# # Placement of the gate activations in the attention schedule

A Trainium2 kernel in raw Bass, reviewed for correctness before it was run.

## The reference

~~~python
import jax
import jax.numpy as jnp
from jax import lax
import numpy as np
D_MODEL = 1024
BATCH = 1
SEQ = 2048
DEPTH = 1
DEC_BATCH = 8
DEC_SEQ = 8
PAST_LEN = 2048
PAGE_SIZE = 128
HEAD_DIM = 64
A_HEADS = 6
A_WIDTH = A_HEADS * HEAD_DIM
DILATED = ((128, 1), (512, 4), (2048, 16))
MAX_WINDOW = 2048
BAND_BLOCK = 128
LRU_BLOCKS = 6
LRU_BLOCK_DIM = 64
LRU_WIDTH = LRU_BLOCKS * LRU_BLOCK_DIM
CONV_W = 4
LRU_C = 8.0
C_HEADS = 6
C_KDIM = 128
C_VDIM = 64
C_KWIDTH = C_HEADS * C_KDIM
C_VWIDTH = C_HEADS * C_VDIM
C_CHUNK = 64
MIX_WIDTH = A_WIDTH + LRU_WIDTH + C_VWIDTH
SPLIT_SIZES = (A_WIDTH, A_WIDTH, A_WIDTH, A_WIDTH, LRU_WIDTH, LRU_WIDTH, C_KWIDTH, C_KWIDTH, C_VWIDTH, C_VWIDTH)
IN_WIDTH = sum(SPLIT_SIZES)
RMS_EPS = 1e-6
kernel_name = 'hybrid_dilated_rglru_hgrn2_step'
def rmsnorm(x, g):
    xf = x.astype(jnp.float32)
    y = xf * lax.rsqrt(jnp.mean(xf * xf, axis=-1, keepdims=True) + RMS_EPS)
    return (y * g.astype(jnp.float32)).astype(x.dtype)
def split_columns(z):
    parts, start = [], 0
    for size in SPLIT_SIZES:
        parts.append(z[..., start:start + size])
        start += size
    return parts
def dilated_branch_prompt(q, k, v, window, dilation):
    b, s, h, dh = q.shape
    n_back = window // dilation
    m = s // dilation
    nb = -(-m // BAND_BLOCK)
    mp = nb * BAND_BLOCK
    def to_blocks(t):
        t = t.reshape(b, m, dilation, h, dh).transpose(0, 2, 1, 3, 4)
        t = jnp.pad(t, ((0, 0), (0, 0), (0, mp - m), (0, 0), (0, 0)))
        return t.reshape(b, dilation, nb, BAND_BLOCK, h, dh)
    def band(t):
        prev = jnp.pad(t, ((0, 0), (0, 0), (1, 0), (0, 0), (0, 0), (0, 0)))[:, :, :-1]
        return jnp.concatenate([prev, t], axis=3)
    qb = to_blocks(q)
    kband = band(to_blocks(k))
    vband = band(to_blocks(v))
    scores = jnp.einsum('brnqhd,brnkhd->brnhqk', qb, kband,
                        preferred_element_type=jnp.float32) * (dh ** -0.5)
    qi = jnp.arange(BAND_BLOCK)[:, None]
    ki = jnp.arange(2 * BAND_BLOCK)[None, :]
    dist = BAND_BLOCK + qi - ki
    blk = jnp.arange(nb)[:, None, None]
    valid = (dist >= 0) & (dist <= n_back) & ((blk > 0) | (ki >= BAND_BLOCK))
    scores = jnp.where(valid[:, None], scores, -jnp.inf)
    mx = jnp.max(scores, axis=-1, keepdims=True)
    p = jnp.exp(scores - mx)
    l = jnp.sum(p, axis=-1, keepdims=True)
    o = jnp.einsum('brnhqk,brnkhd->brnqhd', p, vband.astype(jnp.float32)) / jnp.swapaxes(l, 3, 4)
    lse = jnp.swapaxes((mx + jnp.log(l))[..., 0], 3, 4)
    def from_blocks(t):
        t = t.reshape(b, dilation, mp, *t.shape[4:])[:, :, :m]
        t = jnp.moveaxis(t, 1, 2)
        return t.reshape(b, s, *t.shape[3:])
    return from_blocks(o), from_blocks(lse)
def dilated_branch_sample(q, k_all, v_all, window, dilation, n_buf):
    t_len, dh = q.shape[1], q.shape[-1]
    n_back = window // dilation
    idx = n_buf + jnp.arange(t_len)[:, None] - dilation * jnp.arange(n_back + 1)[None, :]
    valid = idx >= 0
    idx = jnp.maximum(idx, 0)
    kg = jnp.take(k_all, idx, axis=1)
    vg = jnp.take(v_all, idx, axis=1)
    scores = jnp.einsum('bthd,btnhd->bthn', q, kg, preferred_element_type=jnp.float32) * (dh ** -0.5)
    scores = jnp.where(valid[:, None, :], scores, -jnp.inf)
    mx = jnp.max(scores, axis=-1, keepdims=True)
    p = jnp.exp(scores - mx)
    l = jnp.sum(p, axis=-1, keepdims=True)
    o = jnp.einsum('bthn,btnhd->bthd', p, vg.astype(jnp.float32)) / l
    return o, (mx + jnp.log(l))[..., 0]
def combine_by_denominator(branches):
    outs = jnp.stack([o for o, _ in branches], axis=0)
    lses = jnp.stack([l for _, l in branches], axis=0)
    wts = jax.nn.softmax(lses, axis=0)
    return jnp.sum(wts[..., None] * outs, axis=0)
def causal_conv(x_pad, conv_w, conv_b):
    s = x_pad.shape[1] - (CONV_W - 1)
    out = conv_b
    for j in range(CONV_W):
        out = out + x_pad[:, j:j + s] * conv_w[j]
    return out
def rg_lru(xc, h0, w_a, b_a, w_x, b_x, lam):
    bsz, s, _ = xc.shape
    xb = xc.reshape(bsz, s, LRU_BLOCKS, LRU_BLOCK_DIM)
    r = jax.nn.sigmoid(jnp.einsum('bshi,hij->bshj', xb, w_a).reshape(bsz, s, LRU_WIDTH).astype(jnp.float32)
                       + b_a.astype(jnp.float32))
    i = jax.nn.sigmoid(jnp.einsum('bshi,hij->bshj', xb, w_x).reshape(bsz, s, LRU_WIDTH).astype(jnp.float32)
                       + b_x.astype(jnp.float32))
    log_a = -LRU_C * r * jax.nn.softplus(-lam.astype(jnp.float32))
    a = jnp.exp(log_a)
    u = jnp.sqrt(-jnp.expm1(2.0 * log_a)) * (i * xc.astype(jnp.float32))
    def combine(e1, e2):
        a1, b1 = e1
        a2, b2 = e2
        return a1 * a2, a2 * b1 + b2
    a_cum, u_cum = lax.associative_scan(combine, (a, u), axis=1)
    h = a_cum * h0.astype(jnp.float32)[:, None] + u_cum
    return h, h[:, -1]
def hgrn2(q, k, v, logf, s0):
    bsz, s = q.shape[:2]
    L = min(C_CHUNK, s)
    nc = -(-s // L)
    pad = nc * L - s
    def chunks(t):
        t = jnp.pad(t, ((0, 0), (0, pad), (0, 0), (0, 0)))
        return t.reshape(bsz, nc, L, *t.shape[2:]).transpose(1, 0, 3, 2, 4)
    qc, kc, vc, fc = chunks(q), chunks(k), chunks(v), chunks(logf)
    causal = jnp.tril(jnp.ones((L, L), dtype=bool))
    def step(state, inp):
        qt, kt, vt, ft = inp
        bcum = jnp.cumsum(ft, axis=2)
        o_inter = jnp.einsum('bhld,bhdv->bhlv', qt * jnp.exp(bcum), state)
        diff = bcum[:, :, :, None, :] - bcum[:, :, None, :, :]
        decay = jnp.exp(jnp.where(causal[:, :, None], diff, -jnp.inf))
        attn = jnp.einsum('bhtd,bhtsd,bhsd->bhts', qt, decay, kt)
        o = o_inter + jnp.einsum('bhts,bhsv->bhtv', attn, vt)
        blast = bcum[:, :, -1:]
        new_state = (jnp.exp(blast[:, :, 0])[..., None] * state
                     + jnp.einsum('bhsd,bhsv->bhdv', kt * jnp.exp(blast - bcum), vt))
        return new_state, o
    s_fin, o = lax.scan(step, s0.astype(jnp.float32), (qc, kc, vc, fc))
    o = o.transpose(1, 0, 3, 2, 4).reshape(bsz, nc * L, C_HEADS, C_VDIM)[:, :s]
    return o, s_fin
def hybrid_layer(x, kv_buf, conv_buf, h0, s0, lb, norm_g, w_in, conv_w, conv_b,
                 w_a, b_a, w_x, b_x, lam, c_norm_g, w_out):
    bsz, s, _ = x.shape
    h = rmsnorm(x, norm_g)
    z = h @ w_in
    qa, ka, va, ga, xb, gb, qc, fc, ic, gc = split_columns(z)
    qa = qa.reshape(bsz, s, A_HEADS, HEAD_DIM)
    ka = ka.reshape(bsz, s, A_HEADS, HEAD_DIM)
    va = va.reshape(bsz, s, A_HEADS, HEAD_DIM)
    if kv_buf is None:
        branches = [dilated_branch_prompt(qa, ka, va, w, r) for (w, r) in DILATED]
        keep = min(MAX_WINDOW, s)
        k_state, v_state = ka[:, s - keep:], va[:, s - keep:]
    else:
        k_buf, v_buf = kv_buf
        n_buf = k_buf.shape[1]
        k_all = jnp.concatenate([k_buf.astype(ka.dtype), ka], axis=1)
        v_all = jnp.concatenate([v_buf.astype(va.dtype), va], axis=1)
        branches = [dilated_branch_sample(qa, k_all, v_all, w, r, n_buf) for (w, r) in DILATED]
        k_state, v_state = ka, va
    o_a = combine_by_denominator(branches).reshape(bsz, s, A_WIDTH) * jax.nn.silu(ga.astype(jnp.float32))
    x_pad = jnp.concatenate([conv_buf.astype(xb.dtype), xb], axis=1)
    xc = causal_conv(x_pad, conv_w, conv_b)
    hb, h_last = rg_lru(xc, h0, w_a, b_a, w_x, b_x, lam)
    o_b = hb * jax.nn.silu(gb.astype(jnp.float32))
    conv_state = x_pad[:, -(CONV_W - 1):]
    q = jax.nn.silu(qc.astype(jnp.float32)).reshape(bsz, s, C_HEADS, C_KDIM) * (C_KDIM ** -0.5)
    lbh = lb.reshape(C_HEADS, C_KDIM)
    g = lbh + (1.0 - lbh) * jax.nn.sigmoid(fc.astype(jnp.float32)).reshape(bsz, s, C_HEADS, C_KDIM)
    v = ic.astype(jnp.float32).reshape(bsz, s, C_HEADS, C_VDIM)
    oc, s_fin = hgrn2(q, 1.0 - g, v, jnp.log(g), s0)
    oc = oc * lax.rsqrt(jnp.mean(oc * oc, axis=-1, keepdims=True) + RMS_EPS)
    oc = (oc * c_norm_g.astype(jnp.float32).reshape(C_HEADS, C_VDIM)).reshape(bsz, s, C_VWIDTH)
    o_c = oc * jax.nn.silu(gc.astype(jnp.float32))
    mixed = jnp.concatenate([o_a, o_b, o_c], axis=-1).astype(x.dtype)
    y = x + mixed @ w_out
    return y, (k_state, v_state, conv_state, h_last, s_fin)
def setup_inputs(seed: int = 0) -> dict:
    key = jax.random.key(seed)
    ks = jax.random.split(key, 20)
    f32 = jnp.float32
    w_buf = min(MAX_WINDOW, PAST_LEN)
    nrm = lambda k, shape: jax.random.normal(k, shape, dtype=f32)
    return {
        'x_prompt': nrm(ks[0], (BATCH, SEQ, D_MODEL)),
        'x_sample': nrm(ks[1], (DEC_BATCH, DEC_SEQ, D_MODEL)),
        'cache_k_win': nrm(ks[2], (DEPTH, DEC_BATCH, w_buf, A_HEADS, HEAD_DIM)),
        'cache_v_win': nrm(ks[3], (DEPTH, DEC_BATCH, w_buf, A_HEADS, HEAD_DIM)),
        'state_conv': 0.5 * nrm(ks[4], (DEPTH, DEC_BATCH, CONV_W - 1, LRU_WIDTH)),
        'state_lru': 0.5 * nrm(ks[5], (DEPTH, DEC_BATCH, LRU_WIDTH)),
        'state_hgrn': 0.3 * nrm(ks[6], (DEPTH, DEC_BATCH, C_HEADS, C_KDIM, C_VDIM)),
        'norm_g': 1.0 + 0.02 * nrm(ks[7], (DEPTH, D_MODEL)),
        'w_in': nrm(ks[8], (DEPTH, D_MODEL, IN_WIDTH)) * D_MODEL ** -0.5,
        'conv_w': nrm(ks[9], (DEPTH, CONV_W, LRU_WIDTH)) * CONV_W ** -0.5,
        'conv_b': 0.01 * nrm(ks[10], (DEPTH, LRU_WIDTH)),
        'lru_w_a': nrm(ks[11], (DEPTH, LRU_BLOCKS, LRU_BLOCK_DIM, LRU_BLOCK_DIM)) * LRU_BLOCK_DIM ** -0.5,
        'lru_b_a': 0.01 * nrm(ks[12], (DEPTH, LRU_WIDTH)),
        'lru_w_x': nrm(ks[13], (DEPTH, LRU_BLOCKS, LRU_BLOCK_DIM, LRU_BLOCK_DIM)) * LRU_BLOCK_DIM ** -0.5,
        'lru_b_x': 0.01 * nrm(ks[14], (DEPTH, LRU_WIDTH)),
        'lru_lambda': jax.random.uniform(ks[15], (DEPTH, LRU_WIDTH), dtype=f32, minval=4.3, maxval=9.0),
        'hgrn_lb_logits': 0.1 * nrm(ks[16], (DEPTH, C_KWIDTH)),
        'hgrn_norm_g': 1.0 + 0.02 * nrm(ks[17], (DEPTH, C_VWIDTH)),
        'w_out': nrm(ks[18], (DEPTH, MIX_WIDTH, D_MODEL)) * MIX_WIDTH ** -0.5,
        'final_norm_g': 1.0 + 0.02 * nrm(ks[19], (D_MODEL,)),
    }
def reference(x_prompt, x_sample, cache_k_win, cache_v_win, state_conv, state_lru, state_hgrn,
              norm_g, w_in, conv_w, conv_b, lru_w_a, lru_b_a, lru_w_x, lru_b_x, lru_lambda,
              hgrn_lb_logits, hgrn_norm_g, w_out, final_norm_g):
    lb_w = jax.nn.softmax(hgrn_lb_logits.astype(jnp.float32), axis=0)
    lb_all = jnp.cumsum(lb_w, axis=0) - lb_w[0]
    bp = x_prompt.shape[0]
    xp, xs = x_prompt, x_sample
    sp, ss = [], []
    for l in range(DEPTH):
        lw = (norm_g[l], w_in[l], conv_w[l], conv_b[l], lru_w_a[l], lru_b_a[l], lru_w_x[l], lru_b_x[l],
              lru_lambda[l], hgrn_norm_g[l], w_out[l])
        xp, st_p = hybrid_layer(
            xp, None,
            jnp.zeros((bp, CONV_W - 1, LRU_WIDTH), dtype=xp.dtype),
            jnp.zeros((bp, LRU_WIDTH), dtype=jnp.float32),
            jnp.zeros((bp, C_HEADS, C_KDIM, C_VDIM), dtype=jnp.float32),
            lb_all[l], *lw)
        xs, st_s = hybrid_layer(
            xs, (cache_k_win[l], cache_v_win[l]), state_conv[l], state_lru[l], state_hgrn[l],
            lb_all[l], *lw)
        sp.append(st_p)
        ss.append(st_s)
    y_prompt = rmsnorm(xp, final_norm_g)
    y_sample = rmsnorm(xs, final_norm_g)
    k_win_prompt = jnp.stack([t[0] for t in sp])
    v_win_prompt = jnp.stack([t[1] for t in sp])
    k_win_sample = jnp.stack([t[0] for t in ss])
    v_win_sample = jnp.stack([t[1] for t in ss])
    conv_prompt = jnp.stack([t[2] for t in sp])
    conv_sample = jnp.stack([t[2] for t in ss])
    lru_prompt = jnp.stack([t[3] for t in sp])
    lru_sample = jnp.stack([t[3] for t in ss])
    hgrn_prompt = jnp.stack([t[4] for t in sp])
    hgrn_sample = jnp.stack([t[4] for t in ss])
    return (y_prompt, y_sample, k_win_prompt, v_win_prompt, k_win_sample, v_win_sample,
            conv_prompt, conv_sample, lru_prompt, lru_sample, hgrn_prompt, hgrn_sample)
_drawn_inputs = setup_inputs
def setup_inputs(seed=0):
    import zlib
    import numpy as np
    out = dict(_drawn_inputs(seed))
    spreads = {}
    factors = {'state_hgrn': 4.867,
     'lru_b_a': 21.791,
     'lru_b_x': 23.594,
     'hgrn_norm_g': 25.771,
     'final_norm_g': 8.0,
     'cache_k_win': 6.073,
     'cache_v_win': 4.733}
    for name, (base, spread) in spreads.items():
        noise = np.random.default_rng([zlib.crc32(name.encode()), seed]).standard_normal(out[name].shape)
        drawn = base * np.exp(spread * noise) if base else spread * noise
        out[name] = jnp.asarray(drawn.astype(out[name].dtype))
    for name, factor in factors.items():
        out[name] = (out[name] * factor).astype(out[name].dtype)
    return out
~~~

## The kernel before

This version passed the check below.

Parts that the change does not touch are left out, as marked.

~~~python
from contextlib import ExitStack, contextmanager
import itertools
import numpy as np
import concourse.bass as bass
from concourse import mybir
F32 = mybir.dt.float32
F32R = mybir.dt.float32r
I32 = mybir.dt.int32
ALU = mybir.AluOpType
ACT = mybir.ActivationFunctionType
AX_X = mybir.AxisListType.X
P = 128
D = 1024
KD = D // P
SEQ = 2048
NB, NT = 8, 8
NS = NB * NT
T = SEQ + NS
NTILE = SEQ // P
EPS = 1e-6
HD = 64
NH = 6
AW = NH * HD
WIN = 2048
IN_W = 4608
NF = 21
ZQ, ZK, ZGA, ZQC, ZFC = 0, 3, 6, 9, 15
TK, TV, TIC, TGC = 0, AW, 2 * AW, 3 * AW
TCOLS = 4 * AW
NEG = -1.0e30
BASE = 1
DILATED = ((128, 1), (512, 4), (2048, 16))
SCALE = HD ** -0.5
NC = DILATED[1][1]
# ... lines 35 to 60 left out
FG = ((0, 512), (512, 384), (896, 384), (1280, 384), (1664, 448))
NFG = len(FG)
FW = FG[0][1]
TAIL = SEQ - FG[-1][0]
ZCH = [(kind, c) for kind in "qa" for c in range(3)]
FORDER = ([(kind, c) for c in range(3) for kind in "xg"] + [("k", c) for c in range(3)]
          + [s for h in range(NH) for s in (("f", h), ("c", h), ZCH[h])])
CK, CT = FORDER.index(("k", 0)), FORDER.index(("f", 0))
NFC = len(FORDER)
FCOL = {"q": 0, "k": 384, "a": 1152, "x": 1536, "g": 1920, "c": 2304, "f": 3072}
ZROW = {"q": ZQ, "k": ZK, "a": ZGA, "c": ZQC, "f": ZFC}
TGRP = ((3840, TIC), (4224, TGC), (768, TV))
TTILES = [(j * P, P) for j in range(NTILE)] + [(SEQ, NS)]
XTILES = len(TTILES)
NLRU = 3 * NFG
NHG = NH * NFG
HALVES = (64, 32, 16, 8, 4, 2, 1)
NL = len(HALVES)
HPLAN = {0: [("hp6", 2), ("hm0", 1), ("hm1", 1)],
# ... lines 80 to 199 left out
def front(nc, sem, io, con, zf, zt, mab, mt):
    NC3 = AW // P
    XPAD = 3 + SEQ
    PROWS, OROWS = NB * 3 + NB + 4 + 4, NB * 3 + 3 + 1 + NB
# ... lines 204 to 207 left out
    with ExitStack() as ctx:
        def sb(name, shape, dt=F32):
            return ctx.enter_context(nc.sbuf_tensor("f_" + name, shape, dt))
# ... lines 211 to 213 left out
        NR = 2
# ... lines 215 to 224 left out
        NX, NN = 5, 3
# ... lines 226 to 245 left out
        RING = 9
# ... lines 247 to 254 left out
        bank = [ctx.enter_context(nc.psum_tensor(f"f_bank{b}", [P, 512], F32)) for b in range(3)]
        tps = [ctx.enter_context(nc.psum_tensor(f"f_tps{b}", [P, 512], F32)) for b in range(4)]
        op = ctx.enter_context(nc.psum_tensor("f_op", [P, 512], F32))
# ... lines 258 to 274 left out
        S = {n: sem("f_" + n) for n in names}
# ... lines 276 to 280 left out
        RT = 5
        t_raw = lambda k: w_raw[:, (k % RT) * AW:(k % RT + 1) * AW]
        blk = lambda t, k: t[:, k * AW:(k + 1) * AW]
        KPACK = [(m * 4, min(m * 4 + 4, XTILES)) for m in range((XTILES + 3) // 4)]
        NKP = len(KPACK)
        TFIRST = (0, CK, None)
# ... lines 287 to 470 left out
        def _(pool):
            G = nc.gpsimd
# ... lines 473 to 549 left out
        def _(act):
            A = nc.scalar.activation
# ... lines 552 to 727 left out
        def _(dve):
            V = nc.vector
# ... lines 730 to 1033 left out
                    mm = nc.tensor.matmul(lp[x % 2][:, cols], left[:, cols], right[:, cols], start=True, stop=True)
                mm.then_inc(S["pairs"], 1)
            def outputs(v):
                h, g, t0, n, nt, first = unit(v)
                pe.wait_ge(S["taken"], BASE + (NL + 1) * (v + 1))
                pe.wait_ge(S["s_new"], BASE + states_through(v))
                pe.wait_ge(S["qd_ready"], BASE + v + 1)
                if v == 0:
                    pe.wait_ge(S["gc_out"], BASE + XTILES)
                else:
                    pe.wait_ge(S["normed_o"], BASE + v)
                for j in range(nt):
                    out, cols = op[:, j * HD:(j + 1) * HD], slice(j * P, (j + 1) * P)
                    k = first + j
                    mm = nc.tensor.matmul(out, attn[:, cols], v3(vv)[:, j, :], start=True, stop=k == 0)
                    if k:
                        mm = nc.tensor.matmul(out, qd[:, cols], state[k % RING], start=False, stop=True)
                mm.then_inc(S["o_sum"], 1)
            for s in sched:
                kind, a, b = s
                if kind == "v":
                    if a == 0:
                        pe.wait_ge(S["g_row"], BASE + 16)
                        mm = nc.tensor.transpose(bank[2][:, 384:384 + KD], grow, con["ident"][:KD, :KD])
                    else:
                        pe.wait_ge(S["par_in"], BASE + 16 * 9)
                        pe.wait_ge(S["p_copied"], BASE + 1)
                        nc.tensor.matmul(gnorm, con["one"][HD:HD + 1, :], nrow, start=True, stop=True)
                        nc.tensor.transpose(bank[2][:, 400:400 + NH], lrow, con["ident"][:NH, :NH])
                        for c in range(NC3):
                            mm = nc.tensor.transpose(bank[2][:, c * PROWS:(c + 1) * PROWS], prow[:, c * P:(c + 1) * P],
                                                     con["ident"][:PROWS, :PROWS])
                    mm.then_inc(S["p_turned"], 1)
                elif kind == "s":
                    pe.wait_ge(S["states"], BASE + 1)
                    for c in range(NC3):
                        mm = nc.tensor.transpose(tps[2][:OROWS, c * P:(c + 1) * P], ocol[:, c, :], con["ident"][:, :])
                    mm.then_inc(S["s_turned"], 1)
                elif kind == "r":
                    turn(a)
                elif kind == "e":
                    product(("p", a, b), 0, KD // 2)
                elif kind == "p":
                    product(s, KD // 2 if a >= CT else 0, KD)
                elif kind == "t":
                    tile_product(s)
                elif kind == "l" and a < NLRU:
                    n = FG[a % NFG][1]
                    pe.wait_ge(S["conv"], BASE + a + 1)
                    if a == 0:
                        pe.wait_ge(S["w_gate"], BASE + 16 * 4)
                    if a >= 2:
                        pe.wait_ge(S["gates"], BASE + 2 * (a - 1))
                    for k in range(2):
                        nc.tensor.matmul(tps[2 * (a % 2) + k][:, :n], wbd[:, k, a // NFG, :], xc[a % 2][:, :n], start=True,
                                         stop=True).then_inc(S["gate_sum"], 1)
                elif kind == "k":
                    pe.wait_ge(S["z_out"], BASE + z_count[("p", CK + a, NFG - 1)])
                    for m, (j0, j1) in enumerate(KPACK):
                        w = NKP * a + m
                        if w >= 4:
                            pe.wait_ge(S["k_copied"], BASE + w - 3)
                        elif w == 2:
                            pe.wait_ge(S["s_copied"], BASE + 1)
                        for j in range(j0, j1):
                            t0, n = TTILES[j]
                            mm = nc.tensor.transpose(tps[w % 4][:n, (j - j0) * P:(j - j0 + 1) * P], kf[a % 2][:, t0:t0 + n], con["ident"][:, :])
                        mm.then_inc(S["k_turned"], 1)
                elif kind == "hpd":
                    pe.wait_ge(S["gated"], BASE + a + 1)
                    pe.wait_ge(S["c_out"], BASE + a + 1)
                    pairs(a, 0, key, fq)
                elif kind[:2] == "hp":
                    l = int(kind[2])
                    i = NL * a + l
                    pe.wait_ge(S["xlev"], BASE + i + 1)
                    pairs(a, 1 + l, lev[i % 3], lev[i % 3])
                elif kind == "hk":
                    nt = unit(a)[4]
                    pe.wait_ge(S["exp_l"], BASE + a + 1)
                    pe.wait_ge(S["kd_copied"], BASE + a)
                    for j in range(nt):
                        mm = nc.tensor.transpose(kp[:, j * P:(j + 1) * P], kd[:, j * P:(j + 1) * P], con["ident"][:, :])
                    mm.then_inc(S["kd_turned"], 1)
                elif kind == "hu":
                    nt = unit(a)[4]
                    pe.wait_ge(S["kd_copied"], BASE + a + 1)
                    pe.wait_ge(S["v_in"], BASE + 16 * (a + 1))
                    if a:
                        pe.wait_ge(S["s_new"], BASE + states_through(a - 1))
                    for j in range(nt):
                        mm = nc.tensor.matmul(up[:, j * HD:(j + 1) * HD], kdt[:, j * P:(j + 1) * P], v3(vv)[:, j, :], start=True, stop=True)
                    mm.then_inc(S["u_sum"], 1)
                elif kind == "ho":
                    outputs(a)
def multiplicity_mask(V, link, d, low, cnt, out):
    V_ts, V_stt = V.tensor_scalar, V.scalar_tensor_tensor
    (w1, r1), (w2, r2), (w3, r3) = DILATED
    link(V_ts(low, d, r2 - 1, None, ALU.bitwise_and))
    link(V_ts(out, low, 0.0, None, ALU.is_equal))
    link(V_stt(out=out, in0=d, scalar=float(w2), in1=out, op0=ALU.is_le, op1=ALU.mult))
    link(V_stt(out=out, in0=d, scalar=float(w1), in1=out, op0=ALU.is_le, op1=ALU.add))
    link(V_ts(low, d, r3 - 1, None, ALU.bitwise_and))
    link(V_ts(cnt, low, 0.0, None, ALU.is_equal))
    link(V_stt(out=cnt, in0=d, scalar=float(w3), in1=cnt, op0=ALU.is_le, op1=ALU.mult))
    link(V.tensor_tensor(cnt, cnt, out, ALU.add))
    link(V_stt(out=cnt, in0=d, scalar=0.0, in1=cnt, op0=ALU.is_ge, op1=ALU.mult))
    link(V_ts(out, cnt, 0.0, NEG, ALU.is_equal, ALU.mult))
    for k in (2, 3):
        link(V_ts(low.bitcast(F32), cnt, float(k), float(np.log(k)) / SCALE, ALU.is_equal, ALU.mult))
        link(V.tensor_tensor(out, out, low.bitcast(F32), ALU.add))
CLS = SEQ // NC
SB = CLS // P
QR = P // NC
LEAD = 11
def class_masks(V, link, near_d, far_d, low, cnt, near, far):
    (w1, _), (w2, r2), (w3, r3) = DILATED
    link(V.tensor_scalar(near, near_d, 0.0, NEG, ALU.is_lt, ALU.mult))
    link(V.tensor_scalar(cnt[:, 0:2 * P], near_d, float(w1), NEG, ALU.is_gt, ALU.mult))
    link(V.tensor_tensor(near, near, cnt[:, 0:2 * P], ALU.add))
    link(V.tensor_scalar(low, far_d, r3 // r2 - 1, None, ALU.bitwise_and))
    link(V.tensor_scalar(far, low, 0.0, None, ALU.is_equal))
    link(V.scalar_tensor_tensor(out=far, in0=far_d, scalar=float(w3 // r2), in1=far, op0=ALU.is_le, op1=ALU.mult))
    link(V.scalar_tensor_tensor(out=far, in0=far_d, scalar=float(w2 // r2), in1=far, op0=ALU.is_le, op1=ALU.add))
    link(V.scalar_tensor_tensor(out=cnt, in0=far_d, scalar=0.0, in1=far, op0=ALU.is_ge, op1=ALU.mult))
    link(V.tensor_scalar(far, cnt, 0.0, NEG, ALU.is_equal, ALU.mult))
    link(V.tensor_scalar(cnt, cnt, 2.0, float(np.log(2.0)) / SCALE, ALU.is_equal, ALU.mult))
    link(V.tensor_tensor(far, far, cnt, ALU.add))
def project_schedule():
    first = [33 * b // 10 + 3 for b in range(NB)]
    at = {}
    for b, s in enumerate(first):
        for step, kind in enumerate(("sk", "sm", "so")):
            at[s + step] = (kind, b)
    order = []
    for s in range(2 * NTILE):
        i, h = s // 2, s % 2
        kind, b = at.get(s, ("", 0))
        if h == 0 and i:
            order.append(("pt", i + 1))
        if at.get(s + 1, ("",))[0] == "sk":
            order.append(("sr", at[s + 1][1]))
        if kind == "sk":
            order.append(("ss", b))
        order.append(("pp", s))
        if s == 0:
            order.append(("pt", 1))
        if s == 1:
            order.append(("sq", 0))
        if at.get(s - 1, ("",))[0] == "so":
            order.append(("sb", at[s - 1][1]))
        if kind:
            order.append((kind, b))
        order.append(("pe", s))
        if s < 3:
            order.append((("si", "sj", "sl")[s], 0))
        tail = [("sc", b), ("sx", b), ("sn", b)] if kind == "sk" else []
        done = [("pf", i), ("pg", i), ("ph", i)] if h else []
        order += [x for pair in itertools.zip_longest(tail, done) for x in pair if x]
    n = 2 * NTILE
    return order + [("pp", n), ("pe", n), ("pp", n + 1), ("pe", n + 1)] + [(k, NTILE) for k in ("pf", "pg", "ph")]
KM = 3 * AW // P
ROOM, ROOM_END = 17600, 229376
def attend_schedule():
    units = [(h, i, far, m) for h in range(NH) for i in range(SB) for far in (1, 0) for m in range(NC)]
    groups = []
    for h in range(NH):
        for i in range(SB):
            blocks = [(0, a, j) for a in range(NC) for j in (NC * i + a, NC * i + a - 1) if j >= 0]
            blocks += [(1, g, j) for g in range(NC) for j in range(i + 1)]
            groups += [(h, i, blocks[b:b + 4]) for b in range(0, len(blocks), 4)]
    per, gper = len(units) // NH, len(groups) // NH
    ends = [t for t in range(len(groups)) if t + 1 == len(groups) or groups[t + 1][:2] != groups[t][:2]]
    order, made = [("s", 0), ("s", 1), ("ha", 0), ("s", 2), ("hb", 0), ("hc", 0), ("s", 3)], 0
    hgrn = {1: [("hd", 0)], 4: [("he", 0)], 6: [("he", 1)], 8: [("he", 2)], 10: [("hp", 0)]}
    for h in range(NH):
        hgrn[11 + h] = [("ho", h)]
        hgrn[18 + 2 * h] = [("hu", h)]
    hgrn[19], hgrn[21], hgrn[23], hgrn[31] = [("hq", 0)], [("hr", 0)], [("hn", 0)], [("hs", 0)]
    def turn():
        nonlocal made
        order.append(("t", made))
        if made:
            order.append(("o", made - 1))
        if made - 2 in ends:
            order.append(("f", ends.index(made - 2)))
        made += 1
    for u in range(len(units)):
        h, k = u // per, u % per
        order.append(("u", u))
        if h == 0:
            order += hgrn.get(k, [])
        if h + 1 < NH and k in (12, 16, 22):
            order.append(("s", 4 * (h + 1) + (12, 16, 22).index(k)))
        if h and k == 4:
            order.append(("s", 4 * h + 3))
        if h and k in (1, 4):
            order.append(("x" if k == 1 else "z", h - 1))
        if k + 1 == per:
            order.append(("w", h))
        if (h, k) in ((0, 26), (1, 26), (3, 28)):
            order.append(("g", (0, 1, 3).index(h)))
        done = u + 1 - per - LEAD
        while done >= 0 and made < done // per * gper + done % per * gper // per + 1:
            turn()
    left = (NH - 1) * gper - made
    for n in range(left):
        turn()
        if n in (1, 3):
            order.append(("x" if n == 1 else "z", NH - 1))
    order.append(("pl", 0))
    for n in itertools.count():
        if 4 <= n < 4 + KM:
            order.append(("pw", n - 4))
        if n == 8:
            order.append(("pm", 0))
        if n == 14:
            order.append(("pt", 0))
        if made == len(groups):
            break
        turn()
    order += [("o", made - 1), ("f", len(ends) - 1)]
    return units, groups, ends, order + project_schedule()
def attend_project(nc, sem, io, con, zf, zt, mt, mab):
    units, groups, ends, order = attend_schedule()
    PER = len(units) // NH
    NCH = NH // 2
    NEAR = 512
    FAR = WIN - NEAR
    (_, _), (_, _), (w3, r3) = DILATED
    MM = P // NT
    FJ = FAR // r3 // MM
    NJ = NEAR // P
    NFAR = FJ * MM
    NW = NEAR + NT
    NK = NW + NFAR
    KT = FJ + NJ
    R = NH * NT
    WR = 4
    W = NH * NS
    LV = [l for l in range(NL) if 2 * HALVES[l] <= NT]
    with ExitStack() as ctx:
        def sb(name, shape, dt=F32):
            return ctx.enter_context(nc.sbuf_tensor("a_" + name, shape, dt))
        def ps(name, words=512):
            return ctx.enter_context(nc.psum_tensor("a_" + name, [P, words], F32))
        class Place:
            end = ROOM
            def __init__(self, words):
                self.at, self.words, self.used = Place.end, words, 0
                Place.end += 4 * words
            def again(self):
                self.used = 0
                return self
            def tile(self, name, shape, dt=F32):
                size = -(-int(np.prod(shape[1:])) // 8) * 8
                assert self.used + size <= self.words, (name, self.used, size, self.words)
                self.used += size
                return nc.alloc_sbuf_tensor_at("a_" + name, shape, dt, offset=self.at + 4 * (self.used - size))
        keys, probs0, probs1 = Place(14 * 1024), Place(9 * 1024), Place(9 * 1024)
        vals0, vals1, gates0, gates1 = Place(4096), Place(4096), Place(2048), Place(2560)
        turned, scaled, outs, masks = Place(2048), Place(2048), Place(1024), Place(768)
        rest = Place(1456)
        assert Place.end <= ROOM_END
        khi, klo = ([keys.tile(f"{n}{p}", [P, SEQ], F32R) for p in range(2)] for n in ("khi", "klo"))
        qst, qn = keys.tile("qst", [P, SEQ], F32R), keys.tile("qn", [P, SEQ], F32R)
        raw = [keys.tile(f"raw{p}", [P, SEQ // 2]) for p in range(2)]
        pn = [c.tile(f"pn{p}", [P, NTILE, 2 * P]) for p, c in enumerate((probs0, probs1))]
        pf = [c.tile(f"pf{p}", [P, NC, P * SB * (SB + 1) // 2]) for p, c in enumerate((probs0, probs1))]
        vn, vf = ([c.tile(f"{n}{p}", [P, NTILE, P]) for p, c in enumerate((vals0, vals1))] for n in ("vn", "vf"))
        pt = [turned.tile(f"pt{r}", [P, 4 * P]) for r in range(4)]
        diag = scaled.tile("diag", [P, 4 * NC, P])
        gs, gsig = [gates0.tile("gs0", [P, SEQ]), gates1.tile("gs1", [P, SEQ])], gates1.tile("gsig", [P, CLS])
        oa = [outs.tile(f"oa{p}", [P, CLS]) for p in range(2)]
        fmask, nmask = masks.tile("fmask", [P, CLS]), masks.tile("nmask", [P, 2 * P])
        pcol, pcf = rest.tile("pcol", [P, 2], I32), rest.tile("pcf", [P, 3])
        sn, sf = [rest.tile(f"sn{p}", [P, 2, NTILE]) for p in range(2)], [rest.tile(f"sf{p}", [P, NC, 2, SB]) for p in range(2)]
        quarter, unit_row = rest.tile("quarter", [P, NC]), rest.tile("unit_row", [P, QR])
        exch = rest.tile("exch", [P, NC * NC * 2 * SB])
        mix = rest.tile("mix", [P, 6, NC, SB])
        wt = [rest.tile(f"wt{p}", [P, 2, NTILE]) for p in range(2)]
        bank_s, bank_t, bank_x, bank_o = [ps(f"s{b}") for b in range(3)], [ps(f"t{b}") for b in range(2)], ps("x"), ps("o", 1024)
        sp_, tp, xp, op = bank_s, bank_t, bank_x, [bank_o[:, b * 512:(b + 1) * 512] for b in range(2)]
        raw_in = [sem(f"a_raw_in{p}") for p in range(4)]
        v_in = [sem(f"a_v_in{p}") for p in range(2)]
        g_in = [sem(f"a_g_in{p}") for p in range(2)]
        store = [sem(f"a_store{p}") for p in range(2)]
        S = {n: sem("a_" + n) for n in ("iota", "mask", "hi", "split", "q_near", "sig", "silu", "scores", "shifted", "exped", "own",
                                        "masks", "far_out", "far_in", "back_out", "back_in", "apart", "expw", "weights", "diag", "turned", "copied_a", "copied_v", "used", "final",
                                        "held")}
        cls = lambda t: t.rearrange("p (g i) -> p g i", g=NC)
        natural = lambda t: t.rearrange("p (i g) -> p g i", g=NC)
        members = lambda t: t.rearrange("p (i a) -> p a i", a=NC)
        quad = lambda a: slice(a * QR, (a + 1) * QR)
        foff = lambda i: P * i * (i + 1) // 2
        def width(u):
            h, i, far, m = units[u]
            return P * (i + 1) if far else (P if i == m == 0 else 2 * P)
        def probs(u):
            h, i, far, m = units[u]
            if far:
                return pf[h % 2][:, m, foff(i):foff(i) + width(u)]
            return pn[h % 2][:, NC * i + m, 0:width(u)]
        def stat(u, k):
            h, i, far, m = units[u]
            if far:
                return sf[h % 2][:, m, k, i:i + 1]
            return sn[h % 2][:, k, NC * i + m:NC * i + m + 1]
        def prob_block(h, i, block):
            far, m, j = block
            if far:
                return pf[h % 2][:, m, foff(i) + j * P:foff(i) + (j + 1) * P]
            own = NC * i + m
            c = P * (j - max(own - 1, 0))
            return pn[h % 2][:, own, c:c + P]
        owner = ["v" if t % 4 == 3 else "a" for t in range(len(groups))]
        def copied(eng, t):
            mine = owner[t]
            eng.wait_ge(S["copied_" + mine], BASE + owner[:t + 1].count(mine))
        def evacuate(eng, t, mine):
            if owner[t] != mine:
                return
            w = len(groups[t][2]) * P
            eng.wait_ge(S["turned"], BASE + t + 1)
            if t >= 4:
                eng.wait_ge(S["used"], BASE + t - 3)
            if mine == "a":
                nc.scalar.activation(pt[t % 4][:, :w], tp[t % 2][:, :w], ACT.Copy).then_inc(S["copied_a"], 1)
            else:
                nc.vector.tensor_copy(pt[t % 4][:, :w], tp[t % 2][:, :w]).then_inc(S["copied_v"], 1)
        raw += [vals0.again().tile(f"raw{p}", [P, SEQ // 2]) for p in (2,)] + [vals0.tile("raw3", [P, SEQ // 2])]
        raw_of = lambda n: n if n < 4 else n % 2
        raw_count = lambda n: 32 * (1 if n < 4 else (n - 4) // 2 + 2)
        for place in (probs1, vals1, turned, scaled, outs):
            place.again()
        h_qdb, h_vb = probs1.tile("h_qdb", [P, NB, W]), probs1.tile("h_vb", [NS, NH, NB * HD])
        h_kk, h_qc, h_kd, h_bb, h_gg, h_qd, h_lg, h_fc = (probs1.tile("h_" + n, [P, W]) for n in ("kk", "qc", "kd", "bb", "gg", "qd", "lg", "fc"))
        h_s, h_oc, h_gc, h_lrow = vals1.tile("h_s", [P, NB, AW]), vals1.tile("h_oc", [NS, AW]), vals1.tile("h_gc", [NS, AW]), vals1.tile("h_lrow", [NH, P])
        h_qr, h_sq = turned.tile("h_qr", [P, W]), turned.tile("h_sq", [P, W])
        h_lev = [turned.tile(f"h_lev{l}", [P, W]) for l in LV]
        h_gl, h_lbl, h_small = turned.tile("h_gl", [P, NB * NH]), turned.tile("h_lbl", [P, 4, NH]), turned.tile("h_small", [NS, 3, NH])
        h_tiny, h_rowm = turned.tile("h_tiny", [P, 1]), turned.tile("h_rowm", [NS, NB])
        h_cut, h_kdt, h_sqo, h_attn = (scaled.tile("h_" + n, shape) for n, shape in (("cut", [P, W]), ("kdt", [NS, NH * P]), ("sqo", [NS, AW]),
                                                                                 ("attn", [NS, NH, NS])))
        h_vv, h_mask = outs.tile("h_vv", [NS, AW]), [outs.tile(f"h_mask{l}", [NS, NS]) for l in LV]
        h_lp, h_tp, h_op, h_up = bank_t, bank_o, bank_x, [bank_o[:, b * 512:(b + 1) * 512] for b in range(2)]
        H = {x: sem("h_" + x) for x in ("windows", "row_in", "f_in", "q_in", "v_in", "s_in", "turned", "lb", "lb_exp", "const", "sig", "gated",
                                        "log_g", "q_ready", "log_k", "b_ready", "key", "exp_b", "dif_l", "exp_l", "qd_r", "vb_r", "g_last",
                                        "diff", "expd", "xlev", "pairs", "taken", "kd_turned", "kd_copied", "o_sum", "us", "s_tmp", "s_new",
                                        "squared", "stat", "scaled", "normed", "out", "fin", "held", "stored")}
        heads = lambda t: t[:, 0:W].rearrange("p (h t) -> p h t", h=NH)
        seqs = lambda t: t[:, 0:W].rearrange("p (c w) -> p c w", w=NT)
        hblocks = lambda t, hs: t[:, 0:W].rearrange("p (c w) -> p c w", w=2 * hs)
        v3 = lambda t: t.rearrange("p (h v) -> p h v", v=HD)
        hv = lambda h: slice(h * HD, (h + 1) * HD)
        hn = lambda h: slice(h * NS, (h + 1) * NS)
        hw = lambda h: slice(h * P, (h + 1) * P)
        def hgrn_over(eng):
            eng.wait_ge(H["us"], BASE + NH)
            eng.wait_ge(H["s_new"], BASE + NH)
            eng.wait_ge(H["out"], BASE + 1)
        for place in (keys, probs0, probs1, vals0, vals1, gates0, turned, scaled, outs, gates1, masks):
            place.again()
        whi = keys.tile("whi", [P, KM, D], F32R)
        wlo = [(keys if k < 5 else probs0).tile(f"wlo{k}", [P, D], F32R) for k in range(KM)]
        wraw = [probs0.tile(f"wraw{k}", [P, D]) for k in range(WR)]
        mm_, mbt, mhi = ([c.tile(f"{n}{p}", shape, dt) for p, c in enumerate((gates1, probs1))]
                         for n, shape, dt in (("m", [P, AW], F32), ("mb", [P, 6, P], F32), ("mhi", [P, KM, P], F32R)))
        mf, mlo_b = ([c.tile(f"{n}{p}", [P, 3, P], dt) for p, c in enumerate((rest, probs1))] for n, dt in (("mf", F32), ("mlo_b", F32R)))
        mlo_a = [c.tile(f"mlo_a{p}", [P, 6, P], F32R) for p, c in enumerate((probs0, probs1))]
        kk, vv, qbd = vals1.tile("k", [P, KT, AW]), probs1.tile("v", [P, KT + 1, AW]), probs1.tile("qbd", [P, NB, 3 * R])
        kt, selq = vals0.tile("kt", [P, 3, NEAR]), vals0.tile("selq", [NS, P])
        qs, ks, ga, gsg, ot = (vals0.tile(n, [P, 3, NS]) for n in ("qs", "ks", "ga", "gsg", "ot"))
        ptt, sfar = vals0.tile("ptt", [P, KT + 1, R]), vals0.tile("sfar", [P, FJ * NH])
        far_rows, orow = vals0.tile("far_rows", [P, FJ * NH, NT]), vals0.tile("orow", [R, AW])
        qtok, qrep = gates0.tile("qtok", [NS, AW]), gates0.tile("qrep", [P, AW])
        prob, smask = gates0.tile("prob", [R, NK]), gates0.tile("smask", [R, NK])
        sel8, selm = gates0.tile("sel8", [P, NT]), gates0.tile("selm", [P, MM])
        yy, xx = [turned.tile(f"y{p}", [P, D]) for p in range(2)], [scaled.tile(f"x{p}", [P, D]) for p in range(2)]
        gfin, pfar = outs.tile("gfin", [P, D]), masks.tile("pfar", [R, NFAR, NT])
        small = [rest.tile(f"small{p}", [P, 4]) for p in range(2)]
        tcol, tf, sums = rest.tile("tcol", [R, 2], I32), rest.tile("tf", [R, 1]), rest.tile("sums", [R, 4])
        dist = kt[:R].rearrange("p a b -> p (a b)").bitcast(I32)[:, 0:2 * NW].rearrange("p (a b) -> p a b", a=2)
        scnt = pfar[:].rearrange("p a b -> p (a b)")[:, 0:NW]
        ring, yp, mp, ob, scr = bank_t, bank_s[0:2], bank_s[2], bank_x, bank_o
        m_in, x_in, y_out = ([sem(f"p_{n}{p}") for p in range(2)] for n in ("m_in", "x_in", "y_out"))
        w_in = [sem(f"p_w_in{r}") for r in range(WR)]
        Z = {n: sem("p_" + n) for n in ("par_in", "g_in", "k_in", "v_in", "made", "ready", "masked", "sig", "gate", "q_turned",
                                        "q_tok", "sel", "q_spread", "q_rep", "k_turned", "kt_a", "kt_v", "near", "product",
                                        "summed", "apart", "scores", "shifted", "exped", "recip", "normed", "p_near_t",
                                        "p_far_t", "p_near", "p_far", "o_sum", "o_row", "o_back", "out", "held", "w_hi", "w_lo",
                                        "turned", "copied", "hi", "lo", "y_sum", "resid", "square", "mean", "rstd", "final")}
        KLOADS, VLOADS = 16 * (FJ + 1), 16 * (FJ + 2)
        masked_all = 17
        hgrn_const = 4 + 3 * len(LV) + 3
        rows_of = lambda i: P if i < NTILE else NS
        entries = [("T", 0), ("Q", 0)]
        for b in range(NB):
            entries += [("K0", b), ("K1", b), ("K2", b)] + [("Q", b + 1)] * (b + 1 < NB) + [("N", b), ("F", b), ("B", b)]
        def bank(kind, b):
            return ring[entries.index((kind, b)) % 2]
# ... lines 1435 to 1594 left out
        def _(pool):
            G = nc.gpsimd
# ... lines 1597 to 1679 left out
        def _(act):
            A = nc.scalar.activation
# ... lines 1682 to 1797 left out
        def _(dve):
            V = nc.vector
# ... lines 1800 to 2287 left out
def semaphores(nc):
    before = nc.snapshot_sems()
    engines = itertools.cycle((nc.gpsimd, nc.scalar, nc.vector, nc.tensor))
    def sem(name):
        made = nc.alloc_semaphore(name=name)
# ... lines 2293 to 2297 left out
def build(nc, io, upto=99):
    with ExitStack() as ctx:
        scratch = lambda n, sh: io[n] if n in io else nc.dram_tensor(n, sh, F32, kind=io.get("scratch", "Internal")).ap()
# ... lines 2301 to 2304 left out
        con = {
            "ident": ctx.enter_context(nc.sbuf_tensor("c_ident", [P, P], F32)),
            "one": ctx.enter_context(nc.sbuf_tensor("c_one", [P, P], F32)),
            "mhalf": ctx.enter_context(nc.sbuf_tensor("c_mhalf", [P, 1], F32)),
# ... lines 2309 to 2317 left out
_INS = {
# ... lines 2319 to 2326 left out
_OUTS = [
# ... lines 2328 to 2334 left out
def kernel(**inputs):
# ... lines 2336 to 2341 left out
    for name, (own, shape) in _INS.items():
# ... lines 2343 to 2346 left out
        io[own] = nc.dram_tensor(f"in_{own}", a.shape, _mybir.dt.from_np(a.dtype), kind="ExternalInput").ap()
    for own, shape, _ in _OUTS:
        io[own] = nc.dram_tensor(f"out_{own}", shape, _mybir.dt.float32, kind="ExternalOutput").ap()
# ... lines 2350 to 2353 left out
~~~

## The change

The attention phase walks one shared list of steps, and the "g" steps turn each head pair's output gate in `gs` into its SiLU through the staging tile `gsig`. The change delays the early gate step from late in head 0 to unit 8 of head 1. Head 0 is already crowded with the interleaved sample-side HGRN steps, and the first finished output block does not need the gate until some units later. The other two gate steps keep their places.

~~~diff
--- before.py
+++ after.py
@@ -1230,9 +1230,9 @@
         if h and k in (1, 4):
             order.append(("x" if k == 1 else "z", h - 1))
         if k + 1 == per:
             order.append(("w", h))
-        if (h, k) in ((0, 26), (1, 26), (3, 28)):
+        if (h, k) in ((1, 8), (1, 26), (3, 28)):
             order.append(("g", (0, 1, 3).index(h)))
         done = u + 1 - per - LEAD
         while done >= 0 and made < done // per * gper + done % per * gper // per + 1:
             turn()
~~~

## The check

The check is the build for the chip, then a run in the instruction-level simulator with its race detector on. The run must end, and the outputs must be finite and agree with the reference within bounds. The ways it can end:

A. it passes
B. a data race: two accesses to the same memory (SBUF, PSUM or DRAM) that nothing orders, a PSUM bank conflict among them
C. a semaphore race: a wait that different increments can meet, or an increment or clear that is not ordered with a wait and can change what the wait sees
D. deadlock or hang: instructions wait on each other for ever, whether the build finds the cycle, the simulator stops, or the run times out
E. NaN or inf turns up in an output or on the way
F. wrong values: finite, but they differ from the reference by more than the check allows
G. a read of memory that was never written or still holds another tile's data, or an access out of bounds
H. the build refuses the kernel: no space, an operand or instruction that the hardware rules do not allow, or a check of the builder such as low-precision accumulation
I. the chip stops the program with an error

## The review, before the run

**Step list, the riskiest place.** The positions changed to `((1, 8), (1, 26), (3, 28))`, but the chunk number is still `(0, 1, 3).index(h)`, which depends on the head alone.
- Before: (0,26) gives `("g", 0)`, (1,26) gives `("g", 1)`, (3,28) gives `("g", 2)`.
- After: (1,8) gives `(0, 1, 3).index(1)` = 1, (1,26) gives 1 again, and (3,28) gives 2.

The list therefore holds `("g", 1)`, `("g", 1)`, `("g", 2)`, and `("g", 0)` is gone. Python raises nothing, because `index(1)` is valid.

**Is the new position itself late?** No. `per` = SB·2·NC = 4·2·4 = 32 and `LEAD` = 11, so the first `turn()` comes at u = 42, which is (1,10). The groups per row block are 3, 4, 5 and 6, so `gper` = 18 and `ends[0]` = 2. The step `("f", 0)` is emitted in the turn with made = 4, which needs 18·done//32 ≥ 4. That gives done = 8 and u = 50, or (1,18). A real chunk 0 at (1,8) would precede its first use by ten units. The fault would be the number, not the time.

**Semaphores `g_in`, `sig`, `silu`.** The handlers are not shown. The visible code consistently computes thresholds from the step's own index (`BASE + a + 1`, `BASE + t + 1`, `BASE + 16 * (a + 1)`), not from a running count.
- `gates1` is 2560 words: 2048 for `gs1` and 512 for `gsig`. There is one `gsig` of CLS = 512 columns, so a 2048-column chunk passes through it in four pieces.
- ScalarE must wait for VectorE's `silu` before rewriting `gsig`, and VectorE must wait for `sig`.
- For chunk 1, piece 0, the natural number is n = 4. ScalarE needs `silu` ≥ BASE+4 and VectorE needs `sig` ≥ BASE+5.
- At the first "g" step both counters stand at BASE, because chunk 0 never ran. Each engine waits for increments that only the missing step would make.
- With one increment per chunk instead, VectorE would want `sig` = BASE+2 with only one sigmoid made. That is the same stall.

ScalarE also serves the exponentials, and VectorE the masks and a quarter of the evacuations. TensorE and the queues would therefore back up within a few units.

**`gs` buffers.** If loads follow the list, `gs[0]` has no chunk 0 load. `g_in[0]` would get only chunk 2's 16, where the second use would want 32. That is another unmet wait, later on.

**Could a race or wrong data show first?** The second `("g", 1)` could reload `gs[1]` beside the first, giving a write race or an ambiguous `g_in[1]`. Between (1,8) and (1,26) lie `("s", 8)`, `("s", 9)` and `("s", 10)`. Raw load 10 reuses `raw[0]`, since `raw_of` gives n % 2, and it needs load 8 consumed at (1,12). That is beyond the blocked step, so the queue should not reach the second gate load. If the counts were relative, head 0 would be multiplied by a wrong or unwritten `gs[0]`. The index style speaks against this.

**Checked and safe.**
- Chunk 2 at (3,28) comes after head 1's finals, whose groups end around (3,11) plus the lag.
- HGRN steps stay in head 0 and are unchanged, and no PSUM bank assignment changes.
- The `t`, `o`, `f`, `u`, `s` order is unchanged.
- No shape, dtype or allocation changes, so the build's operand checks see nothing new.

The Trainium skill's "Debugging Trainium Hangs" lists an unsatisfiable set of semaphore waits as a first cause of kernel-level hangs. That fits here.

Least trusted place: `order.append(("g", (0, 1, 3).index(h)))` under the new positions.

Chances: A 1%, B 2%, C 3%, D 89%, E 1%, F 2%, G 1%, H 1%, I 0%.
Forecast: D.

## The result

The version deadlocked.

~~~text
DeadlockException: Deadlock detected!
simulate(): machine quiescent with 57 timeline(s) still parked — deadlock:
  core 0 I-14674: parked on SemWait { wait: SyncWait { sync_type: semaphore, id: 113, ant_name: Some("a_split"), wait_mode: sem_ge_imm, wait_value: Some(10), wait_reg: None }, receive_overhead_ns: 0 }
  core 0 I-15110: parked on SemWait { wait: SyncWait { sync_type: semaphore, id: 115, ant_name: Some("a_sig"), wait_mode: sem_ge_imm, wait_value: Some(6), wait_reg: None }, receive_overhead_ns: 35 }
  core 0 I-15112: parked on DeviceAcquire { device: Engine { engine: Pool, component: WAIT_STAGE }, role: OTHER, parts: DeviceParts { mask: 65535, mode: 0 } }
  core 0 I-15114: parked on DeviceAcquire { device: Engine { engine: Pool, component: WAIT_STAGE }, role: OTHER, parts: DeviceParts { mask: 65535, mode: 0 } }
  core 0 I-15116: parked on DeviceAcquire { device: Engine { engine: Pool, component: WAIT_STAGE }, role: OTHER, parts: DeviceParts { mask: 65535, mode: 0 } }
  core 0 I-15119: parked on DeviceAcquire { device: Engine { engine: Pool, component: WAIT_STAGE }, role: OTHER, parts: DeviceParts { mask: 65535, mode: 0 } }
  core 0 I-15600: parked on SemWait { wait: SyncWait { sync_type: semaphore, id: 116, ant_name: Some("a_silu"), wait_mode: sem_ge_imm, wait_value: Some(5), wait_reg: None }, receive_overhead_ns: 8 }
  core 0 I-15602: parked on DeviceAcquire { device: Engine { engine: Activation, component: WAIT_STAGE }, role: OTHER, parts: DeviceParts { mask: 65535, mode: 0 } }
  core 0 I-15604: parked on DeviceAcquire { device: Engine { engine: Activation, component: WAIT_STAGE }, role: OTHER, parts: DeviceParts { mask: 65535, mode: 0 } }
  core 0 I-15606: parked on DeviceAcquire { device: Engine { engine: Activation, component: WAIT_STAGE }, role: OTHER, parts: DeviceParts { mask: 65535, mode: 0 } }
  core 0 I-15608: parked on DeviceAcquire { device: Engine { engine: Activation, component: WAIT_STAGE }, role: OTHER, parts: DeviceParts { mask: 65535, mode: 0 } }
  core 0 I-15610: parked on DeviceAcquire { device: Engine { engine: Activation, component: WAIT_STAGE }, role: OTHER, parts: DeviceParts { mask: 65535, mode: 0 } }
  core 0 I-15612: parked on DeviceAcquire { device: Engine { engine: Activation, component: WAIT_STAGE }, role: OTHER, parts: DeviceParts { mask: 65535, mode: 0 } }
  core 0 I-15614: parked on DeviceAcquire { device: Engine { engine: Activation, component: WAIT_STAGE }, role: OTHER, parts: DeviceParts { mask: 65535, mode: 0 } }
[cut]
~~~

## Why

**Fault.** One line places the gate steps and the next numbers them, and the change edited only the first:

- `if (h, k) in ((1, 8), (1, 26), (3, 28)):`
- `order.append(("g", (0, 1, 3).index(h)))`

The number comes from the head alone. In the old set the heads were 0, 1 and 3, so the numbers were 0, 1, 2. In the new set they are 1, 1 and 3, so the numbers are 1, 1, 2. `(0, 1, 3).index(1)` is legal, so nothing complains while the list is built. The step `("g", 0)` no longer exists, and `("g", 1)` stands twice.

**Arithmetic.** The handlers are left out, but the printed wait values fit one reading exactly.

- A chunk in `gs` has SEQ = 2048 columns and `gsig` has CLS = 512, so a chunk takes four pieces. Chunk 1 begins at piece 4.
- ScalarE may overwrite `gsig` for piece 4 once four pieces are finished: BASE + 4 = 5. The tool shows `a_silu` with `wait_value: Some(5)`, and Activation instructions parked behind it.
- The engine that finishes piece 4 needs five sigmoids: BASE + 5 = 6. The tool shows `a_sig` with `wait_value: Some(6)`. The rows that follow are parked on the Pool wait stage, so that waiter is most likely GpSimd.

**Order of events.** In list order, no gate step now stands ahead of the first `("g", 1)`, at unit 8 of head 1. On that reading both counters are still at BASE = 1 when the engines arrive there.

ScalarE stops before its sigmoid, waiting for `a_silu`. The increments of `a_silu` come from the product, which on the other engine sits behind the wait for `a_sig`. The increments of `a_sig` come from the sigmoid, which sits behind ScalarE's wait. The steps that would break the circle, four sigmoids and four products of chunk 0, are in neither stream. The second `("g", 1)` and `("g", 2)` come later on the same engines and cannot help.

The `a_split` row fits as a consequence. `("s", 0)` to `("s", 7)` precede the blocked step and `("s", 8)` stands at (1, 12), behind it. With one increment per step the counter stops at BASE + 8 = 9, below the wanted 10. Load 10 into `raw[0]` would wait for exactly that, since `raw_of` gives `n % 2`.

**Repair.** None is shown. The smallest that keeps the new position numbers a step by its place in the tuple (not run):

~~~python
gates = ((1, 8), (1, 26), (3, 28))
if (h, k) in gates:
    order.append(("g", gates.index((h, k))))
~~~

This gives 0, 1, 2 again, so the missing increments exist. It removes the cause found here and changes no wait value. Position (1, 8) is ahead of the first consumer in the list: `("f", 0)` needs `made` = 4, hence `done` = 8, u = 50, which is (1, 18). Putting `(0, 26)` back restores the version that passed.

**Not settled.** The list is cut at 14 of 57 parked entries and prints no current semaphore values. The engine of the `a_split` waiter is not printed, and the Pool attribution is read from the neighbouring rows. Whether the repaired list passes at (1, 8) is not run.

## On a chip

Yes: the missing increments are missing from the program itself, so the same waits would never be met and the execution would run into its timeout. This rests on the code and on the Trainium skill's "Debugging Trainium Hangs", which names unsatisfiable semaphore waits as a cause of kernel hangs; nothing was run on a chip.

## The review in hindsight

The forecast was right and so was the cause. The deciding step was to evaluate the unchanged line for each new pair, "`(0, 1, 3).index(1)` = 1, (1,26) gives 1 again", and so to notice that `("g", 0)` was gone. The review then asked separately whether the new position was late, and found it was not, which kept the numbering fault apart from a timing fault.

The thresholds were also derived before the run: four pieces per chunk, first piece n = 4, `silu` at BASE+4 and `sig` at BASE+5. The tool printed 5 and 6. The remark that load 10 would be held back by load 8 agrees with the `a_split` wait of 10.

One detail was off. The review named VectorE as the engine that waits for `sig`, while the parked rows point to Pool. Those handlers are left out above, so the text could not decide it, and the argument does not depend on which engine finishes the piece. It would have been better to say "the other engine".

## What to carry to other kernels

When a step is moved in a schedule list, evaluate every expression that derives its index from its position, and write out the resulting list of step numbers: where waits count from those numbers as here, each must occur once and in order. A lookup such as `index(h)` stays legal when two positions share a head, so it drops one step and doubles another without an error. Where waits are computed from the step's own number, a dropped step leaves the counters short of the next step's thresholds, and engines that hand a buffer to and fro can stop at the first step after the gap.
